# A change to a kernel

A Trainium2 kernel in raw Bass. Each change is traced through the code before it is run; then its result is given, and at the end why.

## The inputs

From the reference program:

~~~python
D_MODEL = 1024
BATCH = 1
SEQ = 256
DEPTH = 2
D_MIX = D_MODEL
HG_HEADS = 4
HG_DK = 128
HG_DV = 128
HG_W = HG_HEADS * HG_DV
HG_CHUNK = 64
NSA_HEADS = 8
NSA_KV_HEADS = 2
NSA_DH = 64
NSA_G = NSA_HEADS // NSA_KV_HEADS
NSA_W = NSA_HEADS * NSA_DH
KV_W = NSA_KV_HEADS * NSA_DH
CMP_BLOCK = 32
CMP_STRIDE = 16
CMP_HIDDEN = 128
SLC_BLOCK = 64
SLC_TOPK = 16
SLC_Q_BLOCK = 64
WINDOW = 512
Q_BLOCK = 128
FORCE_SCORE = 1e4
ROPE_THETA = 500000.0
ROPE_DIM = NSA_DH // 4
PLE_DIM = 256
RMS_EPS = 1e-6
IN_SPLITS = (HG_W,) * 5 + (NSA_W,) + (KV_W,) * 6 + (3 * NSA_HEADS, NSA_W)
IN_COLS = 5 * HG_W + NSA_W + 6 * KV_W + 3 * NSA_HEADS + NSA_W
N_EVEN = (DEPTH + 1) // 2
N_ODD = DEPTH // 2
LRU_WIDTH = D_MODEL // 2
LRU_HEADS = 8
LRU_HEAD_DIM = LRU_WIDTH // LRU_HEADS
LRU_CONV = 4
LRU_C = 8.0
LRU_MIN_RAD = 0.9
LRU_MAX_RAD = 0.999
SC_WIDTH = D_MODEL // 2
SC_CONV = 3
EVEN_IN = 2 * LRU_WIDTH + 3 * SC_WIDTH
SGU_WIDTH = D_MODEL // 2
SGU_HEADS = 8
CHUNK = 128
FOX_HEADS = 8
def setup_inputs(seed=0):
    out = dict(first_inputs(seed))
    for name, value in second_inputs(seed + 1).items():
        if name != "x":
            out[name + "_2"] = value
    return out
def setup_inputs(seed=0):
    import zlib
    import numpy as np
    out = dict(_drawn_inputs(seed))
    spreads = {}
    factors = {'hgrn_onorm_g': 4.602,
     'nsa_qnorm_g': 8.0,
     'nsa_knorm_g': 8.0,
     'cmp_pe': 4.902,
     'ple_norm_g': 5.378,
     'lru_ba_2': 8.0,
     'lru_bx_2': 5.257,
     'sgu_norm_2': 5.59,
     'fox_bf_2': 4.945,
     'sgu_b_2': 2.892}
    for name, (base, spread) in spreads.items():
        noise = np.random.default_rng([zlib.crc32(name.encode()), seed]).standard_normal(out[name].shape)
        drawn = base * np.exp(spread * noise) if base else spread * noise
        out[name] = __import__('jax').numpy.asarray(drawn.astype(out[name].dtype))
    for name, factor in factors.items():
        out[name] = (out[name] * factor).astype(out[name].dtype)
    return out
~~~

## The kernel

This version passes the check below. Parts that the changes do not touch are left out, as marked.

~~~python
from contextlib import ExitStack
import numpy as np
import concourse.bass as bass
from concourse import mybir
P = 128
T = 256
NT = T // P
D = 1024
ND = D // P
DEPTH = 2
HALF = 512
NH4 = HALF // P
# ... lines 13 to 24 left out
BLK = 32
NBLK = P // BLK
NBLK_LVL = 6
# ... lines 28 to 33 left out
AX_X = mybir.AxisListType.X
# ... lines 35 to 39 left out
    parts = [("ident", np.eye(P)), ("ones", np.ones((P, P))),
             ("head_ones", (p[:, None] // 64 == p[None, :] // 64).astype(float))]
# ... lines 42 to 70 left out
    masks = np.stack(levels, axis=1).astype(np.int32).reshape(P, NBLK_LVL * BLK)
# ... lines 72 to 117 left out
    def put(key, src, c0, n, split=True):
# ... lines 119 to 134 left out
LOADS, LOAD_NO, SPLIT_NO = panel_plan()
# ... lines 136 to 140 left out
def build(nc, a, out):
    fills = {}
    bank_fills = [0] * 8
    with ExitStack() as ctx:
        def sb(name, cols, dt=F32):
            return ctx.enter_context(nc.sbuf_tensor(name, [P, cols], dt))
# ... lines 147 to 151 left out
        PS = ctx.enter_context(nc.psum_tensor("ps", [P, 4096], F32))
        ps = [PS[:, 512 * b:512 * (b + 1)] for b in range(8)]
# ... lines 154 to 161 left out
        def v3(t, n, off=0):
            w = t.shape[1] - off
            return t[:, off:off + w].rearrange("p (n w) -> p n w", n=n)
        H = sb("residual", ND * T)
        XP = sb("input_parts", 2 * ND * T, F32R)
        XH, XL = XP[:, 0:ND * T], XP[:, ND * T:2 * ND * T]
        SQ = sb("squares", ND * T)
# ... lines 169 to 175 left out
        VC = sb("vectors", NVT * P)
        IDB = sb("ident_bf16", P, BF16)
        NGB = sb("causal_neg_bf16", P, BF16)
        EPSC = sb("eps", 2)
        LB = sb("lower_bound", 32)
# ... lines 181 to 187 stand in the diff
        SG = FLV = sb("gate_o", 1024)
        unscaled_at = nc.sbuf_base
# ... lines 190 to 195 left out
        QR = sb("q_rope", 1024)
# ... lines 197 to 201 left out
        KZ = sb("k_padded", 2048)
        first_low_at = nc.sbuf_base
        PB = sb("probs", 2 * 768)
# ... lines 205 to 209 left out
        VCB = sb("cmp_values", 512)
# ... lines 211 to 214 left out
        NM = sb("neg_max", 8)
        SM = sb("prob_sums", 8)
        PP = FK
        FP = VCB[:, 0:T]
        FWT = sb("forget_weights", ND * 40, F32R)
        FW = FWT[:, :].rearrange("p (k n) -> p k n", k=ND)
        ONR = sb("ones_rounded", P, F32R)
# ... lines 222 to 231 left out
        h3, xf3, sq3, xh3, xl3 = (v3(t, ND) for t in (H, XF, SQ, XH, XL))
# ... lines 233 to 236 left out
        kz = KZ[:, :].rearrange("p (k par g t) -> p k par g t", k=2, par=2, g=2)
# ... lines 238 to 242 left out
        probs = [[PB[:, b * 768:b * 768 + 256].rearrange("p (r s) -> p r s", r=2),
                  PB[:, b * 768 + 256:b * 768 + 768].rearrange("p (r s) -> p r s", r=2)] for b in range(2)]
# ... lines 245 to 257 left out
        FINAL, OUT, TS = UK[:, :], KZ, SS[:, 0:8]
# ... lines 259 to 261 left out
        def full(eng, name):
            b, k = fills[name]
            eng.wait_ge(psum_full[b], k + 1)
        def free(name):
            return psum_free[fills[name][0]]
        def drained(eng, name):
            b, k = fills[name]
            eng.wait_ge(psum_free[b], k + 1)
        def bank(name):
            return ps[fills[name][0]]
# ... lines 272 to 320 left out
        nmax_ready = sem("neg_max_ready")
        exps_ready = sem("exps_ready")
# ... lines 323 to 328 left out
        forget_ready, sgu_ready, y_ready = sem("forget_ready"), sem("sgu_ready"), sem("mixed_ready")
# ... lines 330 to 355 left out
        GH, GL = sb("ffn_hidden_high", 1024, F32R), sb("ffn_hidden_low", 1024, F32R)
# ... lines 357 to 362 left out
        def _(pe):
            last_done = [None]
            def begin(name, b):
                k = bank_fills[b]
                bank_fills[b] += 1
                fills[name] = (b, k)
                if k > 0:
                    pe.wait_ge(psum_free[b], k)
                return ps[b]
            def done(name, ins):
                order_of[name] = len(order_of)
                ins.then_inc(psum_full[fills[name][0]], 1)
                last_done[0] = name
            next_split = [SLOTS]
            def release(key):
                b, k = fills[last_done[0]]
                freed(key, (psum_full[b], k + 1), order_of[last_done[0]])
# ... lines 380 to 394 left out
            def split(key):
                pe.wait_ge(low_ready, SPLIT_NO[key] + 1)
            def raw_panel(key, nk=ND, n=512):
                return raw[LOAD_NO[key] % SLOTS][:, 0:nk * n].rearrange("p (k n) -> p k n", k=nk)
            def parts(key, nk=ND, n=256):
                s = SPLIT_NO[key] % SLOTS
                return [t[s][:, 0:nk * n].rearrange("p (k n) -> p k n", k=nk) for t in (high_slots, low_slots)]
# ... lines 402 to 405 left out
            def chunk(dst, w, col, mixed=None, normed=None):
                for k in range(ND):
                    if mixed is not None:
                        pe.wait_ge(y_ready, 4 * mixed + k // 2 + 1)
                    if normed is not None:
                        pe.wait_ge(xn_ready, 8 * normed + k + 1)
                    ins = product3(dst, [t[:, k, col:col + P] for t in w], (xh3[:, k, :], xl3[:, k, :]),
                                   k == 0, k == ND - 1)
                return ins
# ... lines 415 to 425 left out
            def two_chunks(name, b, key, mixed=None, normed=None):
                begin(name, b)
                split(key)
                for j in range(2):
                    ins = chunk(ps[b][:, j * T:(j + 1) * T], parts(key), j * P, mixed if j == 0 else None,
                                normed if j == 0 else None)
                done(name, ins)
                release(key)
# ... lines 434 to 542 left out
            def scores(tag, u, q, keys, forget=None):
# ... lines 544 to 552 left out
                for r in range(2):
                    diagonal = ps[b[r]][:, 0:512].rearrange("p (n s) -> p n s", n=2)[:, :, 0:P]
# ... lines 555 to 558 left out
                if forget is not None:
                    for r in range(2):
                        for n in range(NT):
                            w, c = (n + 1) * P, n * P
# ... lines 563 to 568 stand in the diff
                begin(f"{tag}A{u}", 6)
                for r in range(2):
                    pe.transpose(ps[6][:, r * T:r * T + P], probs[bb][0][:, r, :], ident)
# ... lines 572 to 577 left out
            def values(tag, u, pidx, vals, o, start, close=None):
                bb = pidx % 2
                drained(pe, f"{tag}A{u}")
                drained(pe, f"{tag}B{u}")
# ... lines 582 to 606 left out
            nidx, pidx = 0, 0
            for l in range(DEPTH):
# ... lines 609 to 649 left out
                def gate_chunk():
# ... lines 651 to 659 left out
                    if j == 1:
                        done(f"{name}{g}_{l}", ins)
                        release(key)
                        todo(("copy", f"{name}{g}"))
                levels = [(n, g) for n in range(NLVL) for g in range(2)]
                def some(k):
# ... lines 666 to 715 stand in the diff
                    landed((f"cmp{kv}", l))
                    w1 = raw_panel((f"cmp{kv}", l), 16, P)
                    for jj in range(16):
                        c = 32 * (jj % 4)
                        ins = pe.matmul(ps[3][c:c + 32, kv * P:(kv + 1) * P], M2[:, kv, jj, :, :], w1[:, jj, :],
                                        start=(jj < 4), stop=(jj >= 12), tile_position=(0, c), skip_group_check=True)
                done(f"hid4_{l}", ins)
                release(("cmp0", l))
# ... lines 724 to 730 stand in the diff
                    ins = pe.matmul(ps[3][:, kv * 32:(kv + 1) * 32], HP[:, kv * P:(kv + 1) * P],
                                    const("sum_of_four"), start=True, stop=True)
                done(f"hid_{l}", ins)
                todo(("hidden",))
                pe.wait_ge(rope_ready, l + 1)
                for j in range(2):
                    begin(f"qr{j}_{l}", 1 + j)
                    pe.matmul(ps[1 + j][:, :], ident, UW[:, j * 512:(j + 1) * 512], start=True, stop=False)
                    done(f"qr{j}_{l}", pe.matmul(ps[1 + j][:, :], const("rot"),
# ... lines 740 to 748 stand in the diff
                done(f"kr_{l}", pe.matmul(ps[4][:, :], const("rot"), UK[:, 512:1024], start=False, stop=True))
# ... lines 750 to 804 left out
                def unit(u):
                    kind, j = u % 2, u // 2
                    scores(f"n{l}", u, QR[:, j * T:(j + 1) * T], kz[:, kind, :, j // 2, :])
                    todo(("scores", u))
# ... lines 809 to 832 left out
                def output_rows(g, ks):
                    key, b = (f"wo{g}", l), out_banks[g]
                    if ks[0] == 0:
                        begin(f"wo_{l}_{g}", b)
                        split(key)
                    for j in range(2):
                        for k in ks:
                            pe.wait_ge(y_ready, 4 * l + k // 2 + 1)
                            ins = product3(ps[b][:, j * T:(j + 1) * T], [t[:, k, j * P:(j + 1) * P] for t in parts(key)],
                                           (xh3[:, k, :], xl3[:, k, :]), k == 0 and j == 0, True,
                                           skip_group_check=True)
                    if ks[-1] == ND - 1:
                        done(f"wo_{l}_{g}", ins)
                        release(key)
# ... lines 847 to 893 left out
            for l in range(DEPTH):
# ... lines 895 to 916 left out
                else:
# ... lines 918 to 939 left out
                    for g in range(2):
                        two_chunks(f"zu{g}", 5 + g, (f"zu{g}", L))
                        todo(("zu", g))
                    todo(("zg_norm",))
# ... lines 944 to 953 stand in the diff
                        for j in range(2):
                            for n in range(NT):
                                for r in range(2):
                                    hd = 4 * g + 2 * j + r
                                    s = j * T + n * P
                                    ins = pe.matmul(ps[b][64 * r:64 * r + 64, s:s + P],
                                                    QN[:, n * 512 + hd * 64:n * 512 + (hd + 1) * 64],
                                                    AD[:, hd * P:(hd + 1) * P], start=True, stop=True)
                        done(f"sg{g}", ins)
                        todo((f"sg{g}",))
                    def mix_all_tokens():
                        pe.wait_ge(sgu_ready, 1)
                        drained(pe, "wt1")
                        mix_tokens(0)
                        mix_tokens(1)
                    def weigh(u):
                        b = 1 + u // 2
                        if u == 0:
                            drained(pe, "fv1")
                        if u % 2 == 0:
                            begin(f"fo{u // 2}", b)
                        values("f", u, pidx + u, lambda n, r: vh[:, n, (2 * u + r) * 64:(2 * u + r + 1) * 64],
                               ps[b][:, (u % 2) * T:(u % 2 + 1) * T], True,
                               close=f"fo{u // 2}" if u % 2 == 1 else None)
                        if u % 2 == 1:
                            todo(("fo", u // 2))
                    out_banks = (0, 3, 4, 5)
                    def output_rows(g, ks):
                        key, b = (f"wo{g}", L), out_banks[g]
                        if ks[0] == 0:
                            begin(f"wm_{l}_{g}", b)
                            split(key)
                        for j in range(2):
# ... lines 987 to 1015 stand in the diff
                nidx += 1
# ... lines 1017 to 1023 stand in the diff
                    for half in range(2):
                        b = 2 * half
# ... lines 1026 to 1031 left out
                        for j in range(2):
# ... lines 1033 to 1035 left out
                            both = ps[b + j].rearrange("p (s t) -> p s t", s=2)
                            for k in range(ND):
# ... lines 1038 to 1040 left out
                                pe.matmul(both[:, 0, :], w_low, xh3[:, k, :], start=(k == 0), stop=True,
                                          skip_group_check=True)
                                ins = pe.matmul(both, w_high, x_parts[:, :, k, :], start=False, stop=True,
                                                skip_group_check=True)
# ... lines 1045 to 1053 left out
                def down_by_token(par, w, close):
                    for n in range(NT):
                        t = slice(n * P, (n + 1) * P)
                        for h in range(2):
                            for k in range(2):
                                ins = product3(ps[4 + 2 * n + h][:, :], (gh3[par][:, k, t], gl3[par][:, k, t]),
                                               [part[:, k, h * 512:(h + 1) * 512] for part in w], False, True,
                                               skip_group_check=True)
# ... lines 1062 to 1123 left out
        def _(act):
# ... lines 1125 to 1129 left out
            def f(dst, src, func, **kw):
                return nc.scalar.activation(dst, src, func, **kw)
# ... lines 1132 to 1153 left out
            def split_after(name):
                split_high(order_of[name])
            def input_high(nidx, chunks=range(ND)):
                for c in chunks:
                    act.wait_ge(xf_ready, 8 * nidx + c + 1)
                    nc.scalar.copy(xh3[:, c, :], xf3[:, c, :]).then_inc(xh_ready, 1)
            def mixed_high(m, names, quarters=range(4)):
                for g in quarters:
                    if g < 2:
# ... lines 1163 to 1169 stand in the diff
            def unscaled_high(nidx, g):
                for c in (2 * g, 2 * g + 1):
# ... lines 1172 to 1174 left out
            def squares(nidx, ready, between=None, quarters=range(4)):
                if 3 in quarters and nidx not in gains:
                    log_exp()
                for g in quarters:
                    ready(g)
                    if nidx in gains:
                        unscaled_high(nidx, g)
                    f(sq3[:, 2 * g:2 * g + 2, :], h3[:, 2 * g:2 * g + 2, :], ACT.Square).then_inc(sq_ready, 1)
                    if between and g < 3:
                        between(g)
                if 3 in quarters and nidx in gains:
                    log_exp()
            def norm(nidx):
                full(act, f"ms{nidx}")
                f(RINV[:, :], bank(f"ms{nidx}")[:, 0:T], ACT.Ln, bias=EPSC[:, 0:1],
                  scale=1.0 / D).then_inc(free(f"ms{nidx}"), 1)
                drained(act, f"ms{nidx}")
                f(RINV[:, :], RINV[:, :], ACT.Exp, scale=-0.5).then_inc(rinv_ready, 1)
                if nidx < 4 * DEPTH:
                    input_high(nidx)
            def head_rinv(names, dst, width, n):
                for j, name in enumerate(names):
                    full(act, name)
                    w = n // len(names)
                    f(dst[:, j * w:(j + 1) * w], bank(name)[:, 0:w], ACT.Ln, bias=EPSC[:, 0:1],
                      scale=1.0 / width).then_inc(free(name), 1)
                drained(act, names[-1])
                return f(dst, dst, ACT.Exp, scale=-0.5)
            def exps(tag, u, pidx):
                bb = pidx % 2
                act.wait_ge(nmax_ready, pidx + 1)
                if pidx >= 2:
                    act.wait_ge(*turned[pidx - 2])
                for r in range(2):
                    name = f"{tag}S{r}_{u}"
                    for n in range(NT):
                        i = 2 * n + r
# ... lines 1212 to 1217 stand in the diff
                copy_out(f"{tag}B{u}", pt_hi[bb].rearrange("p r t -> p (r t)"), bank(f"{tag}B{u}")[:, 0:T])
                b, k = fills[f"{tag}B{u}"]
                turned[pidx] = (psum_full[b], k + 1)
# ... lines 1221 to 1223 left out
            turned = {}
# ... lines 1225 to 1227 left out
            for g in range(4):
# ... lines 1229 to 1232 left out
                if g == 0:
                    act.wait_ge(half_landed, 16)
                    nc.scalar.copy(high_slots[0][:, 0:PANEL // 2], raw[0][:, 0:PANEL // 2]).then_inc(half_high, 1)
# ... lines 1236 to 1263 left out
            for l in range(DEPTH):
# ... lines 1265 to 1297 left out
                for place, step, *arg in agenda[l]:
# ... lines 1299 to 1392 left out
                    held = (held or (step, *arg) == ("copy", "nz1")) and step != "on"
                    parts_out = (parts_out or step == "hidden_parts") and (step, *arg) != ("copy", "qr1")
                    kv_in = kv_in or step == "cmp_kv"
# ... lines 1396 to 1409 stand in the diff
                for g in range(4):
# ... lines 1411 to 1413 left out
                    f(Y[:, s], bank(name)[:, :], ACT.Sigmoid).then_inc(free(name), 1)
                    if g < 3:
                        split_after(name)
                    if g > 0:
                        squares(nidx, lambda g: act.wait_ge(h_ready, 4 * l + g + 1), quarters=(g - 1,))
            pidx = 8 * DEPTH
            for l in range(DEPTH):
                if l == 0:
                    squares(nidx, lambda g: act.wait_ge(h_ready, 4 * DEPTH + g - 3), quarters=(3,))
# ... lines 1423 to 1478 left out
                else:
# ... lines 1480 to 1491 left out
                    for g in range(2):
# ... lines 1493 to 1495 left out
                        nc.scalar.copy(kz[64:128, g, 1, :, :], src[64:128]).then_inc(free(f"fk{g}"), 1)
                        split_after(f"fk{g}")
                    act.wait_ge(dve_part, 3)
                    link(f(SS[0:8, :], SS[0:8, :], ACT.Exp))
                    f(SS[0:8, :], SS[0:8, :], ACT.Ln, bias=EPSC[0:8, 1:2]).then_inc(act_part, 1)
# ... lines 1501 to 1509 stand in the diff
                                f(QN[:, n * 512:(n + 1) * 512], bank(f"zg{n}")[:, :],
                                  ACT.Gelu_apprx_tanh).then_inc(free(f"zg{n}"), 1)
                            drained(act, "zg1")
# ... lines 1513 to 1520 stand in the diff
                        elif step == "zg_norm":
# ... lines 1522 to 1524 left out
                            f(NT16[:, :], NT16[:, :], ACT.Exp, scale=-0.5).then_inc(act_part, 1)
                        elif step == "zu":
                            g = arg[0]
                            full(act, f"zu{g}")
                            f(SG[:, g * 512:(g + 1) * 512], bank(f"zu{g}")[:, :],
                              ACT.Gelu_apprx_tanh).then_inc(free(f"zu{g}"), 1)
                        split_high(place)
                def output_drained(g):
                    if l == 1 and g < 3:
                        split_after(f"wm_{l}_{g}")
                    drained(act, f"wm_{l}_{g}")
                squares(nidx, output_drained, lambda g: split_after(f"wm_{l}_{g}"))
# ... lines 1537 to 1546 left out
                def taps(par, i, half, src):
                    for j in range(2):
                        c = 2 * half + j
                        m = i * 4 + (2 * par + j + half * NFF)
                        ins = f(glu[par][:, c, :], src[:, j, :], ACT.Identity,
                                scale=VC[:, bass.ds(m + (w0 + 2 * 2 * NFF), 1)],
                                bias=VC[:, bass.ds(m + b0, 1)])
# ... lines 1554 to 1626 left out
        def _(dve):
# ... lines 1628 to 1665 left out
            def scale_out(name, dst, factor=None):
                full(dve, name)
                scaled(dst, bank(name)[:, :], factor).then_inc(free(name), 1)
# ... lines 1669 to 1675 stand in the diff
                V.tensor_tensor(low_slots[slot][:, 0:size], raw[n % SLOTS][:, 0:size], high_slots[slot][:, 0:size].bitcast(F32),
# ... lines 1677 to 1684 left out
            def split_after(name):
                split_low(order_of[name])
            def row_max(tag, u, pidx):
                bb = pidx % 2
                for r in range(2):
                    full(dve, f"{tag}S{r}_{u}")
                b = fills[f"{tag}S0_{u}"][0]
                both = PS[:, 512 * b:512 * (b + 2)].rearrange("p (r s) -> p r s", r=2)
                for n in range(NT):
# ... lines 1694 to 1703 stand in the diff
                    link(V.tensor_tensor(s4.rearrange("p (n r) -> p n r", n=NT),
# ... lines 1705 to 1844 left out
            for l in range(DEPTH):
# ... lines 1846 to 1907 left out
                for place, kind, *arg in agenda[l]:
# ... lines 1909 to 1928 left out
                    elif kind == "gates":
                        split_low(place)
                        for n in range(NT):
# ... lines 1932 to 1939 stand in the diff
                                                    ALU.mult, ALU.mult))
                        qn4 = v3(QN, 4)
# ... lines 1942 to 2038 left out
                    elif kind == "on":
                        name = f"on1_{l}"
                        full(dve, name)
                        V.scalar_tensor_tensor(Y[:, 1536:2048], bank(name)[:, :], 0.5, NZ[:, 512:1024],
                                               ALU.mult, ALU.mult).then_inc(free(name), 1)
# ... lines 2044 to 2052 left out
                        split_low(place)
                add_out(f"wo_{l}_", "", 2 * l + 1)
# ... lines 2055 to 2060 stand in the diff
                    drained(dve, f"pp{g}_{l}")
                    s = slice(g * 512, (g + 1) * 512)
# ... lines 2063 to 2073 left out
            for l in range(DEPTH):
# ... lines 2075 to 2146 left out
                else:
# ... lines 2148 to 2168 left out
                    V.tensor_tensor(SC[0:8, :], SC[0:8, :], bank("fl")[32:40, 0:T], ALU.add).then_inc(free("fl"), 1)
# ... lines 2170 to 2174 left out
                    link(V.tensor_tensor(SC[0:8, :], SS[0:8, :], SC[0:8, :], ALU.subtract))
                    link(V.tensor_tensor_scan(PCT[0:8, :], ones[0:8, 0:1].to_broadcast([8, T]), SC[0:8, :], 0.0,
# ... lines 2177 to 2190 stand in the diff
                            dve.wait_ge(act_part, 6)
                            V.tensor_reduce(NT16[:, :], NZ[:, :].rearrange("p (q d) -> p q d", d=64), AX_X,
                                            ALU.add).then_inc(dve_part, 1)
                        elif kind == "zg_norm":
                            dve.wait_ge(act_part, 7)
                            V.tensor_tensor(QN[:, :].rearrange("p (q d) -> p q d", d=64),
                                            QN[:, :].rearrange("p (q d) -> p q d", d=64),
                                            NT16[:, :].unsqueeze(2).to_broadcast([P, 16, 64]),
                                            ALU.mult).then_inc(sgu_ready, 1)
                        elif kind == "wt":
                            for g in range(2):
                                full(dve, f"wt{g}")
                                V.tensor_tensor(AD[:, g * 512:(g + 1) * 512].rearrange("p (j t) -> p j t", j=4),
                                                v3(bank(f"wt{g}"), 4),
                                                const("upper").unsqueeze(1).to_broadcast([P, 4, P]),
                                                ALU.mult).then_inc(free(f"wt{g}"), 1)
                        elif kind in ("sg0", "sg1"):
# ... lines 2208 to 2218 left out
                            ins.then_inc(free(kind), 1)
                            if g == 1:
                                drained(dve, "sg1")
                                drained(dve, "zu1")
# ... lines 2223 to 2231 stand in the diff
                            V.tensor_copy(Y[:, 1024 + g * 512:1024 + (g + 1) * 512],
# ... lines 2233 to 2238 stand in the diff
                    add_out(f"wm_{l}_", "", nidx)
# ... lines 2240 to 2450 left out
    table, masks = const_table()
# ... lines 2452 to 2459 left out
~~~

## The check

Each version is built for the chip and then run in the instruction-level simulator with its race detector on. The run must end, and the outputs must be finite and agree with the reference within bounds. A version can fail by a data race, a semaphore race, a deadlock, NaN or inf, wrong values, a read of memory that it has not written, or a refusal by the build. The simulator fills memory that was never written with NaN and refuses most reads of bytes that still belong to an earlier tile.

## Change 1, to the kernel above

~~~diff
--- before.py
+++ after.py
@@ -181,7 +181,9 @@
         GQ = sb("q_gain_scaled", 2)
         SPC = sb("lru_rate", 40)
         W2 = sb("cmp_w2", 256)
+        forget_key_at = nc.sbuf_base
         FK = sb("forget_key", 2048)
+        FR = nc.alloc_sbuf_tensor_at("forget_rows", [P, 2048], F32R, offset=forget_key_at)
         FG, KQ = FK[:, 0:1024], FK[:, 1024:2048]
         AD = sb("decay_diag", 1024)
         VH = sb("values_hg", 1024)
@@ -563,6 +565,14 @@
                             ins = pe.matmul(ps[b[r]][:, c:c + w], ONR[:, :], forget[:, r, 0:w],
                                             start=False, stop=True, skip_group_check=True)
                         done(f"{tag}S{r}_{u}", ins)
+            def masks(tag, j):
+                for r in range(2):
+                    begin(f"{tag}W{r}_{j}", 2 + r)
+                    begin(f"{tag}D{r}_{j}", 4 + r)
+                for b, w in ((2, T), (3, T), (4, P), (5, P)):
+                    diagonal = ps[b][:, 0:2 * w].rearrange("p (k s) -> p k s", k=2)[:, :, w - P:w]
+                    pe.matmul(diagonal, IDB[:, :], NGB[:, :].unsqueeze(1).to_broadcast([P, 2, P]),
+                              start=True, stop=True, skip_group_check=True)
             def turn(tag, u, pidx):
                 bb = pidx % 2
                 pe.wait_ge(p_ready, pidx + 1)
@@ -666,50 +676,22 @@
                     for _ in range(min(k, len(levels))):
                         level(*levels.pop(0))
                 some(2)
-                for g in range(2):
-                    key = (f"nq{g}", l)
-                    begin(f"nq{g}_{l}", 1 + g)
-                    split(key)
-                    for j in range(2):
-                        ins = chunk(ps[1 + g][:, j * T:(j + 1) * T], parts(key), j * P)
-                        if j == 0:
-                            some(1)
-                    done(f"nq{g}_{l}", ins)
-                    release(key)
-                    todo(("copy", f"nq{g}"))
-                    some(1)
-                begin(f"kcvc_{l}", 3)
-                split(("kv0", l))
-                for j in range(2):
-                    ins = chunk(ps[3][:, j * T:(j + 1) * T], parts(("kv0", l)), j * P)
-                    if j == 0:
-                        some(1)
-                done(f"kcvc_{l}", ins)
-                release(("kv0", l))
-                todo(("blocks",))
-                some(1)
-                begin(f"ks_{l}", 4)
-                split(("kk", l))
-                for j in range(2):
-                    ins = chunk(ps[4][:, j * T:(j + 1) * T], parts(("kk", l)), j * P)
-                    if j == 0:
-                        some(1)
-                done(f"ks_{l}", ins)
-                release(("kk", l))
-                todo(("k_square",))
-                some(1)
+                for name, b, key, step in ((f"nq0_{l}", 1, "nq0", ("copy", "nq0")), (f"nq1_{l}", 2, "nq1", ("copy", "nq1")),
+                                           (f"kcvc_{l}", 3, "kv0", ("blocks",)), (f"ks_{l}", 4, "kk", ("k_square",))):
+                    two_chunks(name, b, (key, l))
+                    todo(step)
+                    some(2)
                 tokens([f"vv{n}_{l}" for n in range(NT)], 5, [(f"vv{h}", l) for h in range(2)], VV,
-                       lambda: some(1))
+                       lambda: some(2))
                 todo(("gates",))
                 pe.wait_ge(qsq_ready, l + 1)
                 for j in range(2):
                     product(f"qss{j}_{l}", 1 + j, 512, head_ones, SQ[:, j * 512:(j + 1) * 512])
                 todo(("q_norm",))
-                some(1)
                 pe.wait_ge(ksq_ready, l + 1)
                 product(f"kss_{l}", 4, 512, head_ones, UK[:, 0:512])
                 todo(("k_norm",))
-                some(1)
+                some(2)
                 pe.wait_ge(blocks_ready, l + 1)
                 begin(f"hid4_{l}", 3)
                 for kv in range(2):
@@ -724,7 +706,6 @@
                 release(("cmp1", l))
                 todo(("hidden_parts",))
                 gate_chunk()
-                some(1)
                 drained(pe, f"hid4_{l}")
                 begin(f"hid_{l}", 3)
                 for kv in range(2):
@@ -740,9 +721,8 @@
                                                  UW[:, 1024 + j * 512:1024 + (j + 1) * 512],
                                                  start=False, stop=True))
                     todo(("copy", f"qr{j}"))
-                some(1)
+                some(2)
                 gate_chunk()
-                some(16)
                 pe.wait_ge(k_rope_ready, l + 1)
                 begin(f"kr_{l}", 4)
                 pe.matmul(ps[4][:, :], ident, UK[:, 0:512], start=True, stop=False)
@@ -944,10 +924,25 @@
                     pe.wait_ge(forget_ready, 2)
                     drained(pe, "fq1")
                     drained(pe, "fk1")
-                    def unit(u):
-                        scores("f", u, QR[:, u * T:(u + 1) * T], kz[:, u // 2, :, u % 2, :],
-                               v3((GH, GL)[u // 2], 4)[:, 2 * (u % 2):2 * (u % 2) + 2, :])
-                        todo(("scores", u))
+                    forget_rows = [FR[:, 1024 * p:1024 * (p + 1)].rearrange("p (i r t) -> p r i t", i=2, r=2)
+                                   for p in range(2)]
+                    def pair_scores(p):
+                        masks("f", p)
+                        for n, w, b in ((1, T, 2), (0, P, 4)):
+                            for i in range(2):
+                                for r in range(2):
+                                    h = slice(64 * r, 64 * r + 64)
+                                    pe.matmul(ps[b + r][:, i * w:(i + 1) * w],
+                                              QR[h, (2 * p + i) * T + n * P:(2 * p + i) * T + (n + 1) * P],
+                                              kz[h, p, r, i, 0:w], start=False, stop=True, tile_position=(64 * r, 0),
+                                              skip_group_check=True)
+                        for n, w, b, name in ((1, T, 2, "W"), (0, P, 4, "D")):
+                            for r in range(2):
+                                ins = pe.matmul(ps[b + r][:, 0:2 * w].rearrange("p (i s) -> p i s", i=2), ONR[:, :],
+                                                forget_rows[p][:, r, :, 0:w], start=False, stop=True,
+                                                skip_group_check=True)
+                                done(f"f{name}{r}_{p}", ins)
+                        todo(("scores", p))
                     def mix_tokens(g):
                         b = 6 + g
                         begin(f"sg{g}", b)
@@ -987,29 +982,42 @@
                             for k in ks:
                                 pe.wait_ge(y_ready, 4 * L + k // 2 + 1)
                                 ins = product3(ps[b][:, j * T:(j + 1) * T], [t[:, k, j * P:(j + 1) * P] for t in parts(key)],
-                                               (xh3[:, k, :], xl3[:, k, :]), k == 0 and j == 0, True,
+                                               tuple(t[:, k * T:(k + 1) * T] for t in ((GH, GL) if k < 4 else (XH, XL))), k == 0 and j == 0, True,
                                                skip_group_check=True)
                         if ks[-1] == ND - 1:
                             done(f"wm_{l}_{g}", ins)
                             release(key)
-                    unit(0)
-                    for u in range(4):
-                        todo(("normalise", u))
-                        if u < 3:
-                            unit(u + 1)
-                        if u == 0:
-                            tokens(["fv0", "fv1"], 0, [("fv0", L), ("fv1", L)], between=mix_all_tokens)
-                            todo(("fv",))
-                        else:
-                            output_rows(u - 1, range(0, 4))
-                            weigh(u - 1)
+                    def turned(u):
                         turn("f", u, pidx + u)
                         todo(("turned", u))
+                    def first_value_half():
+                        pe.wait_ge(sgu_ready, 1)
+                        drained(pe, "wt1")
+                        mix_tokens(0)
+                        todo(("normalise", 1))
+                        mix_tokens(1)
+                        turned(0)
+                        pair_scores(1)
+                    pair_scores(0)
+                    todo(("normalise", 0))
+                    tokens(["fv0", "fv1"], 0, [("fv0", L), ("fv1", L)], between=first_value_half)
+                    todo(("fv",))
+                    turned(1)
+                    todo(("normalise", 2))
+                    output_rows(0, range(0, 4))
+                    weigh(0)
+                    weigh(1)
+                    turned(2)
+                    todo(("normalise", 3))
+                    output_rows(1, range(0, 4))
+                    turned(3)
+                    output_rows(0, range(4, 6))
+                    weigh(2)
+                    weigh(3)
                     output_rows(1, range(4, 6))
-                    weigh(3)
-                    output_rows(0, range(4, 6))
+                    output_rows(2, range(0, 2))
                     output_rows(0, range(6, 8))
-                    output_rows(2, range(4, 6))
+                    output_rows(2, range(2, 6))
                     output_rows(1, range(6, 8))
                     output_rows(2, range(6, 8))
                     normed_last[nidx] = "fv1"
@@ -1017,7 +1025,7 @@
                 if l == 0:
                     output(f"wm_{l}_", L)
                 else:
-                    two_chunks(f"wm_{l}_3", out_banks[3], ("wo3", L))
+                    output_rows(3, range(ND))
                 ffn_base[l] = up0 = [bank_fills[b] for b in range(4)]
                 q0 = SPLIT_NO[("gate", l, 0)]
                 def up(par, i, first=False, last=False):
@@ -1163,7 +1171,7 @@
                         act.wait_ge(yf_ready, 2 * m + g + 1)
                     else:
                         drained(act, names[g - 2])
-                    high = GH if m == DEPTH and g < 2 else XH
+                    high = GH if m >= DEPTH and g < 2 else XH
                     nc.scalar.copy(high[:, g * 512:(g + 1) * 512], Y[:, g * 512:(g + 1) * 512]).then_inc(yh_ready, 1)
             def log_exp():
                 nc.scalar.preload_act_table_set(LOG_EXP)
@@ -1212,6 +1220,19 @@
                         ins = f(probs[bb][n][:, r, :], bank(name)[:, n * P:n * P + (n + 1) * P], ACT.Exp,
                                 bias=NM[:, 4 * bb + i:4 * bb + i + 1], accum_out=SM[:, 4 * bb + i:4 * bb + i + 1])
                     ins.then_inc(free(name), 1)
+            def exps_of_kind(tag, j, k, pair):
+                act.wait_ge(nmax_ready, pair + 1)
+                if j > 0:
+                    full(act, f"{tag}B{2 * (j - 1) + k}")
+                for n, name in ((1, "W"), (0, "D")):
+                    for r in range(2):
+                        w, i = (n + 1) * P, 4 * k + 2 * n + r
+                        ins = f(probs[k][n][:, r, :], bank(f"{tag}{name}{r}_{j}")[:, k * w:(k + 1) * w], ACT.Exp,
+                                bias=NM[:, i:i + 1], accum_out=SM[:, i:i + 1])
+                        if k == 1:
+                            ins.then_inc(free(f"{tag}{name}{r}_{j}"), 1)
+                if k == 0:
+                    ins.then_inc(exps_ready, 1)
             def turned_copies(tag, u, pidx):
                 bb = pidx % 2
                 copy_out(f"{tag}A{u}", pt_lo[bb].rearrange("p r t -> p (r t)"), bank(f"{tag}A{u}")[:, :])
@@ -1396,14 +1417,13 @@
                     if (not held or (step, *arg) == ("turned", 6)) and not parts_out and (not in_units or step == "turned"):
                         split_high(place, len(SPLIT_KEYS) if kv_in else SPLIT_NO[("hz1", l)])
                 split_after(f"wo_{l}_0")
-                squares(nidx, lambda g: drained(act, f"wo_{l}_{g}"), lambda g: split_after(f"wo_{l}_{g}") if g < 2 else None)
-                split_after(f"wo_{l}_2")
+                squares(nidx, lambda g: drained(act, f"wo_{l}_{g}"), lambda g: split_after(f"wo_{l}_{max(2 * g, 1)}") if g < 2 else None)
                 def pp_out(g):
                     copy_out(f"pp{g}_{l}", PP[:, g * 512:(g + 1) * 512], bank(f"pp{g}_{l}")[:, :])
+                norm(nidx)
+                nidx += 1
                 pp_out(0)
                 pp_out(1)
-                norm(nidx)
-                nidx += 1
                 pp_out(2)
                 pp_out(3)
                 split_after(f"pp3_{l}")
@@ -1501,9 +1521,14 @@
                     split_after("fl")
                     for place, step, *arg in agenda[DEPTH + l]:
                         if step == "scores":
-                            exps("f", arg[0], pidx + arg[0])
+                            for k in range(2) if arg[0] == 0 else range(1):
+                                exps_of_kind("f", arg[0], k, 16 + arg[0])
                         elif step == "turned":
                             turned_copies("f", arg[0], pidx + arg[0])
+                            if arg[0] == 0:
+                                mixed_high(DEPTH + l, None, (0, 1))
+                            elif arg[0] == 1:
+                                exps_of_kind("f", 1, 1, 16 + 1)
                         elif step == "zg":
                             for n in range(NT):
                                 full(act, f"zg{n}")
@@ -1513,8 +1538,6 @@
                             f(NZ[:, :], QN[:, :], ACT.Square).then_inc(act_part, 1)
                         elif step == "fv":
                             copy_out("fv0", vh[:, 0, :], bank("fv0")[:, :])
-                            full(act, "fv1")
-                            mixed_high(DEPTH + l, None, (0, 1))
                             copy_out("fv1", vh[:, 1, :], bank("fv1")[:, :])
                         elif step == "fo":
                             mixed_high(DEPTH + l, ["fo0", "fo1"], (2 + arg[0],))
@@ -1669,7 +1692,7 @@
             def mixed_low(m, i):
                 s = slice(i * 512, (i + 1) * 512)
                 dve.wait_ge(yh_ready, 4 * m + i + 1)
-                high, low = (GH, GL) if m == DEPTH and i < 2 else (XH, XL)
+                high, low = (GH, GL) if m >= DEPTH and i < 2 else (XH, XL)
                 V.tensor_tensor(low[:, s], Y[:, s], high[:, s].bitcast(F32), ALU.subtract).then_inc(y_ready, 1)
             def low_part(n, slot, count, size=PANEL):
                 dve.wait_ge(high_ready, count)
@@ -1694,10 +1717,25 @@
                     ins = V.tensor_reduce(NM[:, 4 * bb + 2 * n:4 * bb + 2 * n + 2],
                                           both[:, :, n * P:n * P + (n + 1) * P], AX_X, ALU.max, negate=True)
                 ins.then_inc(nmax_ready, 1)
+            def row_max_of_kinds(tag, j):
+                for n, name in ((1, "W"), (0, "D")):
+                    for r in range(2):
+                        full(dve, f"{tag}{name}{r}_{j}")
+                    b, w = fills[f"{tag}{name}0_{j}"][0], (n + 1) * P
+                    both = PS[:, 512 * b:512 * (b + 2)].rearrange("p (r s) -> p r s", r=2)[:, :, 0:2 * w]
+                    ins = V.tensor_reduce(NM[:, :].rearrange("p (k n r) -> p n r k", k=2, n=NT)[:, n],
+                                          both.rearrange("p r (k s) -> p r k s", k=2), AX_X, ALU.max, negate=True)
+                ins.then_inc(nmax_ready, 1)
             def normalise(tag, u, pidx, gate=None):
                 bb = pidx % 2
                 s4 = SM[:, 4 * bb:4 * bb + 4]
-                drained(dve, f"{tag}S1_{u}")
+                if tag != "f":
+                    drained(dve, f"{tag}S1_{u}")
+                elif bb == 0:
+                    dve.wait_ge(exps_ready, u // 2 + 1)
+                else:
+                    for name in ("W0", "W1", "D0", "D1"):
+                        drained(dve, f"{tag}{name}_{u // 2}")
                 link(V.tensor_scalar(s4, s4, 1e-30, None, ALU.max))
                 link(V.reciprocal(s4, s4))
                 if gate is not None:
@@ -1932,8 +1970,6 @@
                             drained(dve, f"vv{n}_{l}")
                         link(V.tensor_scalar(GT[:, :], GT[:, :], 1.0, None, ALU.add))
                         V.reciprocal(GT[:, :], GT[:, :]).then_inc(gates_ready, 1)
-                        if l == 0:
-                            recurrence_rate()
                     elif kind == "q_norm":
                         dve.wait_ge(q_rinv_ready, l + 1)
                         link(V.scalar_tensor_tensor(QN[:, :], QN[:, :], GQ[:, l:l + 1], HZ[:, :],
@@ -2055,6 +2091,8 @@
                 normed(2 * l + 1, "ple_norm_g", 8 * l)
                 if l == DEPTH - 1:
                     V.memset(PB[:, 0:1024], 0.0).then_inc(bd_zeroed, 1)
+                if l == 0:
+                    recurrence_rate()
                 split_after(f"pp3_{l}")
                 for g in range(4):
                     drained(dve, f"pg{g}_{l}")
@@ -2177,14 +2215,18 @@
                                               ALU.mult, ALU.add))
                     link(V.tensor_copy(FP[0:8, :].bitcast(F32R), PCT[0:8, :]))
                     link(V.tensor_tensor(FP[32:40, :], PCT[0:8, :], FP[0:8, :], ALU.subtract))
-                    for i, t in enumerate((GH, GL)):
-                        V.tensor_tensor(v3(t, 4), FP.unsqueeze(1).to_broadcast([P, 4, T]),
+                    for i in range(2):
+                        V.tensor_tensor(v3(FR[:, 1024 * i:1024 * (i + 1)], 4), FP.unsqueeze(1).to_broadcast([P, 4, T]),
                                         const("sum_of_four")[:, 4 * i:4 * i + 4].unsqueeze(2).to_broadcast([P, 4, T]),
                                         ALU.mult).then_inc(forget_ready, 1)
                     split_after("fl")
+                    in_first = False
                     for place, kind, *arg in agenda[DEPTH + l]:
                         if kind == "scores":
-                            row_max("f", arg[0], 8 * DEPTH + arg[0])
+                            row_max_of_kinds("f", arg[0])
+                            if arg[0] == 1:
+                                mixed_low(DEPTH + l, 0)
+                                mixed_low(DEPTH + l, 1)
                         elif kind == "normalise":
                             normalise("f", arg[0], 8 * DEPTH + arg[0])
                         elif kind == "zg":
@@ -2223,9 +2265,6 @@
                                 for i in range(2):
                                     s = slice(i * 512, (i + 1) * 512)
                                     V.tensor_tensor(Y[:, s], HZ[:, s], SG[:, s], ALU.mult).then_inc(yf_ready, 1)
-                        elif kind == "fv":
-                            mixed_low(DEPTH + l, 0)
-                            mixed_low(DEPTH + l, 1)
                         elif kind == "fo":
                             g = arg[0]
                             full(dve, f"fo{g}")
@@ -2233,6 +2272,8 @@
                                           bank(f"fo{g}")[:, :]).then_inc(free(f"fo{g}"), 1)
                             mixed_low(DEPTH + l, 2 + g)
                         if (kind, *arg) != ("turned", 0):
+                            in_first = (kind, *arg) == ("scores", 0) or in_first and kind != "scores"
+                        if not in_first:
                             split_low(place)
                 nidx += 1
                 if l == 0:
~~~

### Trace

1. The diff in order.
- FR: an F32R view, 2048 columns, at `forget_key_at`, where FK starts.
- PE `masks`: opens banks 2,3 (W) and 4,5 (D), writes the causal term.
- PE level loop: `some` counts regrouped, `some(16)` dropped.
- PE fox: `pair_scores`, FR as forget rows, `output_rows` reads GH/GL for k<4, new issue order, `output_rows(3, range(ND))`.
- ACT: `mixed_high` uses GH for m>=2; `exps_of_kind`; `norm` ahead of `pp_out(0)`; split points moved; fox steps moved.
- DVE: `mixed_low`, `row_max_of_kinds`, `normalise` waits, `recurrence_rate` moved, FR writes, `mixed_low` at scores 1, `in_first`.

2. FR bytes. Does anything live sit in FK? DVE writes FR with two instructions, each `.then_inc(forget_ready, 1)`; PE has `pe.wait_ge(forget_ready, 2)`. Both names start after W2. PP is FK, used in the earlier PLE stage. The fox key goes from the bank straight to `kz[64:128, g, 1, :, :]`. No printed line reads FK after FR is written. The operand is F32R as GH was.

3. Forget indices. The old head was 4(u//2)+2(u%2)+r. New: `"p (i r t) -> p r i t"` at half p gives block 2i+r, head 4p+2i+r, with u=2p+i. Equal. `forget_rows[p][:, r, :, 0:w]` is [P,2,w], as is the destination. Closed.

4. PSUM bits. `masks` for bank 2: w=256, so columns 128:256 and 384:512 get start=True. By the Trainium skill's PSUM page, that clears the bits of the whole bank and sets those columns. The QK matmul for i=0 covers 0:256: 0:128 is overwritten, 128:256 is added. For i=1, likewise. D: w=128, columns 0:256 masked, all added. The forget matmul then adds everywhere. No second start=True follows in the bank, so nothing is lost.

5. QK operands. r=0 uses rows 0:64, row tile 0, bank b; r=1 uses rows 64:128, row tile 64, bank b+1. Could two row tiles meet in one bank? r picks the bank and the row tile together, so each bank sees one small row tile. Key `kz[h, p, r, i, 0:w]` matches the old `kz[:, u//2, :, u%2, :]`, and par 1 is the half ACT copies at 64:128. Queries n=1 see 256 keys, n=0 see 128. Closed.

6. Row maxima. NM as "(k n r) -> p n r k" at n gives [P, r, k], element 4k+2n+r. The input is [P, r, k, s], reduced over s. ACT reads `i = 4 * k + 2 * n + r`. `normalise` takes SM[4bb:4bb+4] with bb=u%2=k. All match.

7. Counts. nmax_ready stood at 16 after the earlier units; now it gets 17 and 18, and ACT waits `pair + 1` = 17, 18. exps_ready rises once per pair at k=0: 1, 2; DVE waits u//2+1 = 1 for u=0, 2 for u=2. No printed line of the old code increments exps_ready; left-out lines are not guessed at. p_ready follows normalise order 0,1,2,3.

8. Overwrites in pair 1. Can DVE rewrite NM while ACT still reads it for pair 0, k=1? `row_max_of_kinds` waits full W0_1..., and `begin` for that waits psum_free, which ACT raises only with k=1. Closed. Probs[0] and SM[0:4] in exps(1,0): ACT waits full fB0, which follows turn 0, which follows normalise 0. For k=1, ACT waits full fB1. Closed the same way.

9. Transposed copies pt[bb]. turned(0) and turned(1) use slots 0 and 1. weigh(0), weigh(1) are issued before turned(2) and turned(3), so A2's full comes after the last read of slot 0, and A3's after that of slot 1. The TensorE page says matmuls start and complete in program order. Closed.

10. Progress of the first pair.
- PE: pair_scores(0), first half of fv, sg0, sg1, turn 0, pair_scores(1), second half of fv.
- DVE: row_max 0, normalise 0 (exps_ready 1), sg0, normalise 1, sg1 (yf_ready 7, 8), row_max 1, then mixed_low 0 and 1.
- ACT: exps k=0,1; turned copies 0; mixed_high 0,1 on yf_ready 7, 8; exps(1,0).
PE turn 0 needs p_ready 17, already given. DVE mixed_low needs yh_ready 13, 14, which ACT raises before its scores 1 step. No cycle.

11. `in_first`. From scores 0 to scores 1 DVE makes no low parts. Does PE wait for fv0's? The last printed panel before is zu1; fv0's slot is freed by zu1 or an earlier panel, and so is fv1's, and the items zu and zg_norm precede scores 0, where `split_low(place)` still runs. fv1 is needed only after pair_scores(1) is issued, and scores 1 sets in_first False. `("turned", 0)` leaves it True, harmlessly. No deadlock from this.

12. The rest of fox. turn 1 has p_ready 18; ACT then runs exps(1,1), which frees banks 2 to 5. normalise 2 has exps_ready 2; normalise 3 drains all four names. fo1 takes bank 2, wm_1_1 bank 3, wm_1_2 bank 4, wm_1_3 bank 5, each through `begin`. Bank 0 waits for fv0's copy, made in step fv. weigh(0) waits drained fv1.

13. Mixed inputs. GH[:, k*256:(k+1)*256] for k=0..3 covers quarters 0 and 1; XH has 2 and 3. Both writers switch on m>=DEPTH and g<2. XH quarters are written after fo0, later than the fv products. `output_rows(3, range(ND))` reads the same split, where `two_chunks` would have read stale XH for k<4. FFN hidden writes to GH follow later PE fills. j=1, k=0 uses start=False on cleared bits, so it overwrites.

14. Levels. New total is 2+8+2+2+2=16 if `between` runs once; old was 15 then 16 more. NLVL is left out; NBLK_LVL is 6 and P=128 gives 7 halvings, so 16 suffices if there are no more than 8 levels. The agenda is written by the same PE trace, so ACT and DVE follow the order.

15. PLE. `split_after(wo_1)` after quarter 0 and `wo_2` after quarter 1 wait on PE fills whose panels are split earlier. `norm` before `pp_out(0)`: whether PE needs pp0 drained before ms is in left-out lines. `recurrence_rate` after `normed`: its scratch is left out too. Neither shows a fault.

16. Weighing. No printed line fails. The riskiest new access is DVE's rewrite of NM and ACT's of SM/probs for pair 1, closed by `begin`'s wait on psum_free and by `full(act, f"{tag}B{2 * (j - 1) + k}")`. Remaining doubt sits with the moved `norm`, `recurrence_rate` and NLVL. The forecast is a pass.

Verdict before the run: it passes the check (chance of passing: 77 in 100).

### Result

The version passed the check. It also gave the right result on a Trainium2 chip.

## Why change 1 passed

A near version failed with a data race:

~~~text
PsumBankConflict: PSUM bank conflict (core 0): Activation READ(ps) and the earlier PE WRITE(ps) both use PSUM bank 2, partitions 0-31, and nothing orders them: the earlier instruction is PE instruction #5546 and engine Activation is only synchronized with PE instructions through #5533.
Prior Instruction I-5690 :  PE Matmult out=[dt.float32@ps_set+1024:[[4096, 128], [1, 512]]] in=[dt.float32r@forget_rows_49_set:[[2048, 128], [512, 2], [1, 256]], dt.float32r@ones_rounded_set:[[128, 128], [1, 128]]] start_tensor_calc=False stop_tensor_calc=True tile_size=(128, 128) tile_position=(0, 0)  update:S[psum_full2]++1
[cut]
~~~

From that version to this one (the hunks that bear on the fault; 12 others are left out):

~~~diff
--- before.py
+++ after.py
@@ -1551,11 +1523,11 @@
                         if step == "scores":
                             for k in range(2) if arg[0] == 0 else range(1):
-                                exps_of_kind("f", arg[0], k, 0 + arg[0])
+                                exps_of_kind("f", arg[0], k, 16 + arg[0])
                         elif step == "turned":
-                            if arg[0] == 1:
-                                exps_of_kind("f", 1, 1, 0 + 1)
                             turned_copies("f", arg[0], pidx + arg[0])
-                        elif step == "sg1":
-                            mixed_high(DEPTH + l, None, (0, 1))
+                            if arg[0] == 0:
+                                mixed_high(DEPTH + l, None, (0, 1))
+                            elif arg[0] == 1:
+                                exps_of_kind("f", 1, 1, 16 + 1)
                         elif step == "zg":
                             for n in range(NT):
~~~

The fragile place is `exps_of_kind`. It reads banks 2 to 5 with no `full` wait on the W or D fills. Except for pair 1 with k = 1, where the wait on the `B1` fill also comes after that pair's score matmuls on the PE, its order behind PE comes only through DVE: `row_max_of_kinds` waits `full(dve, f"{tag}{name}{r}_{j}")` for all four fills, then raises `nmax_ready` on its last reduce, and ACT waits `act.wait_ge(nmax_ready, pair + 1)`.

No printed line resets the semaphore for the fox stage. The earlier units take indices below `8 * DEPTH`, so it stands at 16. This version passes `16 + arg[0]` and `16 + 1`, so the waits are 17 and 18, which only the two fox row maxima can meet.

The near version passed `0 + arg[0]` and `0 + 1`. Those waits of 1 and 2 had been met long before. The message fits: Activation reads bank 2 while known to be ordered with PE only through #5533, and the conflicting write is #5546. Its output `ps_set+1024` is bank 2, it updates `psum_full2`, and its `forget_rows` operand carries no offset, which makes it the W0 forget matmul of pair 0. The Activation instruction is not printed in full; it is likely the W0 exponential of k = 0.

The rule that two engines on one bank and quadrant must be ordered is in the message and on the Trainium skill's PSUM page. That a wait must name a count which only the new work reaches follows from the code.

The trace in hindsight. The forecast was right. Step 7 decided it: 16 before the stage, waits of 17 and 18. It did not say that this wait is also ACT's only order behind PE for pair 0, and step 16 ranked the NM and probs rewrites as riskiest instead.

Recounted: `yf_ready` 7 and 8, `yh_ready` 13 and 14, `p_ready` 17 and 18, and level counts of 16 now against 15 plus 16 before all hold.

Steps 11, 14 and 15 rested on left-out lines: the slot count, NLVL, and the order of `ms` against pp0 together with the scratch of `recurrence_rate`. The pass settles that the check met no fault there; the chip run gave the right result too.

To carry over. When a new consumer of PSUM is ordered behind the PE only through another engine's running semaphore, add up the count already reached by earlier stages and check that the wait names a value only the new producer can reach.
